# A change to a kernel

A Trainium2 kernel in raw Bass. Each change is traced through the code before it is run; then its result is given, and at the end why.

## The inputs

From the reference program:

~~~python
D_MODEL = 1024
BATCH = 1
SEQ = 256
DEPTH = 2
N_MIXERS = 2
N_HEADS = 16
HEAD_DIM = D_MODEL // N_HEADS
BLOCK_Q = 128
POOL_WINDOWS = (2, 4, 8, 16)
N_POOL_GROUPS = len(POOL_WINDOWS)
POOL_GROUP = D_MODEL // N_POOL_GROUPS
D_FF = 2816
PLE_DIM = 256
EPS = 1e-6
CHUNK = 64
Q_BLOCK = 128
ROPE_THETA = 10000.0
LN_EPS = 1e-5
RMS_EPS = 1e-6
DN_ALPHA = (2 * DEPTH) ** 0.25
DN_BETA = (8 * DEPTH) ** -0.25
N_MLA = (DEPTH + 1) // 2
N_DSA = DEPTH // 2
MLA_HEADS = 8
MLA_NOPE = 128
MLA_ROPE = 64
MLA_V = 128
MLA_Q_RANK = 384
MLA_KV_RANK = 256
MLA_IN = MLA_Q_RANK + MLA_KV_RANK + MLA_ROPE
DSA_HEADS = 8
DSA_HEAD_DIM = D_MODEL // DSA_HEADS
IDX_HEADS = 8
IDX_DIM = 64
DSA_TOPK_MAX = 256
DSA_HD = DSA_HEADS * DSA_HEAD_DIM
DSA_IN = 3 * DSA_HD + IDX_HEADS * IDX_DIM + IDX_DIM + IDX_HEADS
PEER_HEADS = 8
PEER_NKEYS = 128
PEER_EXPERTS = PEER_NKEYS * PEER_NKEYS
PEER_QDIM = 256
PEER_TOPK = 16
PEER_TOK_BLOCK = 128
_drawn_inputs = setup_inputs
def setup_inputs(seed=0):
    out = dict(first_inputs(seed))
    for name, value in second_inputs(seed + 1).items():
        if name != "x":
            out[name + "_2"] = value
    return out
def setup_inputs(seed=0):
    import zlib
    import numpy as np
    out = dict(_drawn_inputs(seed))
    spreads = {}
    factors = {'q_norm': 3.008,
     'k_norm': 3.19,
     'norm_ple': 3.528,
     'mla_q_norm_2': 8.0,
     'mla_kv_norm_2': 8.0}
    for name, (base, spread) in spreads.items():
        noise = np.random.default_rng([zlib.crc32(name.encode()), seed]).standard_normal(out[name].shape)
        drawn = base * np.exp(spread * noise) if base else spread * noise
        out[name] = __import__('jax').numpy.asarray(drawn.astype(out[name].dtype))
    for name, factor in factors.items():
        out[name] = (out[name] * factor).astype(out[name].dtype)
    return out
~~~

## The kernel

This version passes the check below. Parts that the changes do not touch are left out, as marked.

~~~python
import numpy as np
from contextlib import ExitStack, contextmanager
import concourse.bass as bass
from concourse import mybir
F32 = mybir.dt.float32
F32R = mybir.dt.float32r
U32 = mybir.dt.uint32
ALU = mybir.AluOpType
ACT = mybir.ActivationFunctionType
AX_X = mybir.AxisListType.X
P = 128
# ... lines 12 to 17 stand in the diff
FC = D_FF // P
HEADS, HD = 16, 64
WINDOWS = (2, 4, 8, 16)
EPS, LN_EPS = 1e-6, 1e-5
ALPHA = (2 * DEPTH) ** 0.25
# ... lines 23 to 26 left out
NK = 128
K16 = 16
UNIT = 1024
RAW, SPLIT = 6, 4
# ... lines 31 to 37 left out
IDENT, IOTA, HALF, ONE, QG, KG, G_MLA = 0, 128, 256, 257, 258, 259, 260
G_NORM = 265
G_LN = G_NORM + 8 * KD
N_CONST = G_LN + 2 * DEPTH * 2 * KD
ARENA = NK * T
A_Q, A_K, A_V, A_QT, A_KT = 0, 2048, 4096, 6144, 8192
# ... lines 44 to 47 left out
A_XN, A_SQ = 28672, 30720
A_POOLC, A_SCALE = 10240, 12288
# ... lines 50 to 77 left out
    at = 0
    for part, count in unit_plan():
# ... lines 80 to 85 left out
DOWN_1, UP_1 = unit_at("down", 1), unit_at("up", 1)
# ... lines 87 to 93 stand in the diff
ROW_RING, DIAG_RING, GROUP = 9, 8, 2
# ... lines 95 to 113 left out
class Tally:
    def __init__(self, eng, start=()):
        self.eng, self.at, self.step, self.i = eng, dict(start), {}, None
# ... lines 117 to 119 left out
    def after(self, sem, n=1):
        self.at[sem.name] = self.at.get(sem.name, 0) + n
        return self.value(sem)
    skip = after
# ... lines 124 to 126 left out
        self.step = {s.name: n for s, n in steps}
# ... lines 128 to 134 left out
        self.i, self.step = None, {}
def program(nc, stream, x_in_dram, consts, stickc, poolc, scalec, ropec, lnc, subkeys, out):
    with ExitStack() as ctx:
# ... lines 138 to 153 left out
        def sem(name):
            return ctx.enter_context(nc.semaphore(name))
        x = sb("x", [P, TB, D])
        w_hi = sb("w_hi", [P, SPLIT, UNIT], F32R)
        cst = sb("cst", [P, N_CONST])
        zero = sb("zero", [1, P], F32R)
        small = sb("small", [P, 96])
# ... lines 161 to 165 left out
        ps = ctx.enter_context(nc.psum_tensor("ps", [P, 8, 512], F32))
        landed = [sem(f"landed{s}") for s in range(RAW)]
# ... lines 168 to 180 stand in the diff
        turned = sem("turned")
# ... lines 182 to 225 left out
        relay_out = [sem(f"relay_out{s}") for s in range(RELAY_OUT)]
# ... lines 227 to 237 left out
        ident = cst[:, IDENT:IDENT + P]
        iota = cst[:, IOTA:IOTA + P]
        def area(at, n):
            return arena[:, at:at + n]
        def tok(at, n):
            return area(at, TB * n).rearrange("p (b n) -> p b n", b=TB)
        def blk(at, n, w=T):
# ... lines 245 to 251 stand in the diff
        silu, prod = blk(A_FFN, 2), blk(A_FFN + 2 * T, 2)
        keep = arena[:, :].rearrange("p (c t) -> p c t", t=T)
        stay, logw = blk(A_STAY, HEADS, PAIR), blk(A_LOGW, HEADS, PAIR)
        sigma = tok(A_Q, D)
        ln_g, ln_b = pad[:, 0:D], pad[:, D:2 * D]
        N_PAIRS = HEADS // 2
        near = pad[:, 0:HOT * 4 * NK].rearrange("p (s n) -> p s n", n=NK)
        gate_cells = nc.dram_tensor("gate_cells", [NK * NK * T, 1], F32)
        token = sb("token", [P, TB])
        cell, experts = hot[:, 0, :].bitcast(U32), hot[:, 1, :]
        both_rows = nc.dram_tensor("both_rows", [NK * NK, 2 * D], F32)
# ... lines 263 to 268 stand in the diff
            u = Q_EARLY + n
            return [] if n % 2 or u >= 2 * H2 else [v for v in (u, u + 1) if v < 2 * H2]
# ... lines 271 to 290 stand in the diff
                pool.tensor_tensor(small[:, dst:dst + n], small[:, src:src + n],
                                   cst[:, HALF:HALF + 1].broadcast_to([P, n]), ALU.pow).then_inc(rstd_ready, 1)
# ... lines 293 to 300 stand in the diff
                    s = (first + n) % RELAY_IN
                    if n >= RELAY_IN:
                        pool.wait_ge(relay_turned, first + n - RELAY_IN + 1)
                    pool.dma_start(area(A_RELAY_IN + UNIT * s, UNIT),
                                   stream[DOWN_1 + first + n]).then_inc(relay_in[s], 16)
                for n in range(RELAY_IN):
                    load(n)
                for n in range(PER_FFN):
                    s = (first + n) % RELAY_OUT
                    pool.wait_ge(relay_turned, first + n + 1)
                    for a in range(4):
                        rows = both_rows[P * (first + n):P * (first + n) + P, T * a:T * a + T]
                        pool.dma_start(rows.rearrange("(c r) k -> r c k", r=32),
                                       arena[32 * a:32 * a + 32, A_RELAY_OUT + UNIT * s:A_RELAY_OUT + UNIT * s + UNIT]
# ... lines 315 to 322 stand in the diff
                for n in range(half * part, half * part + half):
# ... lines 324 to 334 left out
            def load_gates(copies):
                rows = gate_cells.rearrange("(c i t) o -> c i (t o)", c=NK, i=NK)
                for b in range(TB):
                    pool.wait_ge(scattered[b], 16 * PICKS // TB)
                for c in range(NK):
                    if c >= GATE_RING:
                        pool.wait_ge(weighted, c - GATE_RING + 1)
                    pool.dma_start(hot[:, c % GATE_RING, :], rows[c]).then_inc(gates_in[c % GATE_RING], 16)
                    copy_up(copies[len(copies) * c // NK:len(copies) * (c + 1) // NK])
            def copy_up(units):
                for n in units:
                    if n >= 2:
                        pool.wait_ge(up_copied[n % 2], 16 * (n // 2))
                    pool.dma_start(both_rows[P * n:P * n + P, D:2 * D], stream[UP_1 + n]).then_inc(up_copied[n % 2], 16)
# ... lines 349 to 371 left out
            for i in range(DEPTH):
                norm()
# ... lines 374 to 379 stand in the diff
                    pool.dma_start(area(A_POOLC, 2048), poolc).then_inc(pool_in, 16)
                    pool.dma_start(area(A_SCALE, D), scalec).then_inc(pool_in, 16)
                if i == 0:
                    power(32, 64, 32)
                    power(32, 64, 32)
                    pool.wait_ge(stick_in, t.after(stick_in, 16))
                    stick_breaking()
                x_changed()
                norm()
# ... lines 389 to 394 stand in the diff
                x_changed()
            for i in range(DEPTH):
                at = M_ROPE if i == 0 else S_ROPE
                pool.dma_start(area(at, ROPE_COLS), ropec).then_inc(rope_in, 16)
                pool.dma_start(pad[:, :], lnc[2 * i]).then_inc(ln_in, 16)
# ... lines 400 to 402 left out
                else:
# ... lines 404 to 421 stand in the diff
            units = [0]
            def step(ins):
                ins.then_inc(act_step, 1)
                act.wait_ge(act_step, t.after(act_step))
            def split(n=1):
                for _ in range(n):
                    u = units[0]
                    units[0] += 1
                    act.wait_ge(landed[u % RAW], t.after(landed[u % RAW], 16))
                    free = t.after(unit_used)
                    if u >= SPLIT:
                        act.wait_ge(unit_used, free)
# ... lines 434 to 449 stand in the diff
                    if gain is None:
                        ins = act.activation(act_hi[:, 2 * b:2 * b + 2, :], ps[:, 4 + b, :], ACT.Copy)
                    else:
                        for k in (2 * b, 2 * b + 1):
                            ins = act.activation(act_hi[:, k, :], ps[:, 4 + b, (k % 2) * T:(k % 2) * T + T],
                                                 ACT.Copy, scale=cst[:, gain + k:gain + k + 1])
                    ins.then_inc(turned_hi, 1)
            def turned_ln(n):
                for b in range(4):
                    act.wait_ge(turned, t.after(turned))
# ... lines 460 to 466 left out
            def keep_turned(dst, banks, gain=1.0):
                for n, b in enumerate(banks):
                    act.wait_ge(turned, t.after(turned))
                    act.activation(dst[:, 512 * n:512 * n + 512], ps[:, b, :], ACT.Copy,
                                   scale=gain).then_inc(turned_kept, 1)
            def product_done():
                act.wait_ge(unit_used, t.value(unit_used))
            def keep_acc(dst, s, n=D, func=ACT.Copy):
                product_done()
# ... lines 476 to 497 stand in the diff
                    group = range(first, first + STICK_GROUP)
# ... lines 499 to 504 left out
                    for p in group:
                        m = ln[:, 2 * (p % 4):2 * (p % 4) + 2, :]
                        act.activation(m, m, ACT.Ln, bias=cst[:, ONE:ONE + 1]).then_inc(ln_done, 1)
# ... lines 508 to 517 left out
            def attention(sm_at, pt_at):
                sm, pT = blk(sm_at, H2, PAIR), blk(pt_at, H2, PAIR)
                for n in range(H2 + 2):
                    if n < H2:
                        act.wait_ge(max_ready, t.after(max_ready))
                        for b, (lo, hi) in enumerate(((0, P), (P, PAIR))):
                            ins = act.activation(sm[:, n, lo:hi], sm[:, n, lo:hi], ACT.Exp,
                                                 bias=stats[:, 2 * n + b:2 * n + b + 1],
                                                 accum_out=stats[:, 16 + 2 * n + b:17 + 2 * n + b])
# ... lines 527 to 532 left out
            def layer_norm():
                for b in range(TB):
                    act.wait_ge(mean_ready, t.after(mean_ready))
                    act.activation(sq[:, b, :], x[:, b, :], ACT.Square,
                                   bias=small[:, 12 + b:13 + b],
                                   accum_out=small[:, 10 + b:11 + b]).then_inc(stat_ready, 1)
            def exp_gates(n, at):
                act.wait_ge(best_ready, t.after(best_ready))
                e = gates[:, at:at + K16]
                act.activation(e, e, ACT.Exp, bias=stats[:, n:n + 1],
                               accum_out=stats[:, 16 + n:17 + n]).then_inc(gates_exp, 1)
# ... lines 544 to 549 left out
            def gathered():
# ... lines 551 to 569 left out
                for n in range(ITEMS):
# ... lines 571 to 584 left out
                    if n + 2 < ITEMS:
# ... lines 586 to 602 stand in the diff
                    split(KD)
                    keep_acc(v_tok, 0)
# ... lines 605 to 626 stand in the diff
                    c_tok = tok(M_C, 704)
                    split(KD)
                    product_done()
                    for b in range(TB):
                        ins = act.activation(c_tok[:, b, :], acc(0, 704)[:, b, :], ACT.Copy)
                    ins.then_inc(acc_kept, 1)
                    act.wait_ge(acc_kept, KEPT_MLA)
                    for c, (lo, hi) in enumerate(((0, Q_RANK), (Q_RANK, Q_RANK + KV_RANK))):
                        for b in range(TB):
                            ins = act.activation(sq[:, b, lo:hi], c_tok[:, b, lo:hi], ACT.Square,
                                                 accum_out=small[:, 8 + 2 * c + b:9 + 2 * c + b])
                    ins.then_inc(stat_ready, 1)
                    for b in range(3):
                        act.wait_ge(turned, t.after(turned))
# ... lines 641 to 730 left out
        def _(dve):
            t = Tally(dve)
            units = [0]
            relayed = [0]
            def step(ins):
                ins.then_inc(dve_step, 1)
                dve.wait_ge(dve_step, t.after(dve_step))
            def split(n=1):
                for _ in range(n):
                    u = units[0]
                    units[0] += 1
                    dve.wait_ge(hi_done, t.after(hi_done))
                    dve.tensor_tensor(w_lo[:, u % RAW, :], raw[:, u % RAW, :],
# ... lines 744 to 753 stand in the diff
                    if gain is None:
# ... lines 755 to 762 left out
            def low_with_gain(k, src, gain):
                return dve.scalar_tensor_tensor(act_lo[:, k, :], src, cst[:, gain + k:gain + k + 1],
                                                act_hi[:, k, :].bitcast(F32), ALU.mult, ALU.subtract)
            def turned_ln():
                for b in range(4):
# ... lines 768 to 785 stand in the diff
                    if n >= RELAY_OUT:
                        dve.wait_ge(relay_out[n % RELAY_OUT], 64 * (n // RELAY_OUT))
                    dve.transpose(area(A_RELAY_OUT + UNIT * (n % RELAY_OUT), UNIT)
                                  .rearrange("p (c k s) -> p c k s", c=4, k=KD),
                                  area(A_RELAY_IN + UNIT * (n % RELAY_IN), UNIT)
                                  .rearrange("p (k c r) -> p c k r", k=KD, c=4)).then_inc(relay_turned, 1)
                def relays(c):
# ... lines 793 to 816 stand in the diff
                flat = rows.rearrange("p b n -> p (b n)")
                sqf = sq.rearrange("p b n -> p (b n)")
                step(dve.tensor_tensor(sqf, flat, flat, ALU.mult))
                split()
                step(dve.tensor_reduce(small[:, 32:64], sqf.rearrange("p (h d) -> p h d", d=HD), AX_X, ALU.add))
                dve.tensor_scalar(small[:, 32:64], small[:, 32:64], scale, eps, ALU.mult,
                                  ALU.add).then_inc(var_ready, 1)
                split(4)
                dve.wait_ge(rstd_ready, t.after(rstd_ready))
                heads = flat.rearrange("p (h d) -> p h d", d=HD)
                dve.tensor_tensor(heads, heads, small[:, 64:96].unsqueeze(2).broadcast_to([P, 32, HD]),
                                  ALU.mult).then_inc(rows_ready, 1)
# ... lines 829 to 833 left out
            def stick_breaking():
# ... lines 835 to 840 left out
                for p in range(N_PAIRS):
# ... lines 842 to 846 left out
                    dve.scalar_tensor_tensor(soft[:, s, :], z, 0.0, ln[:, r, :], ALU.max,
                                             ALU.add).then_inc(soft_done, 1)
# ... lines 849 to 896 left out
            def layer_norm(rows=False):
                if rows:
                    dve.wait_ge(up_used, PICKS)
                else:
                    product_done(1)
                for b in range(TB):
                    step(dve.scalar_tensor_tensor(x[:, b, :], x[:, b, :], ALPHA, acc(0)[:, b, :], ALU.mult,
                                                  ALU.add, accum_out=small[:, 8 + b:9 + b]))
                    dve.tensor_scalar(small[:, 12 + b:13 + b], small[:, 8 + b:9 + b], -1.0 / D, None,
# ... lines 906 to 915 stand in the diff
                dve.wait_ge(ln_in, t.after(ln_in, 16))
                for b in range(TB):
                    xb = x[:, b, :]
                    step(dve.tensor_tensor(xb, xb, ln_g, ALU.mult))
# ... lines 920 to 930 stand in the diff
                    head_norm(k_tok, 1.0 / HD, EPS)
# ... lines 932 to 964 stand in the diff
                    split(KD)
                    dve.wait_ge(acc_kept, t.after(acc_kept))
                    dve.wait_ge(rope_in, t.after(rope_in, 16))
# ... lines 968 to 973 left out
                    dve.wait_ge(stat_ready, t.after(stat_ready))
                    dve.tensor_scalar(small[:, 0:2], small[:, 8:10], 1.0 / Q_RANK, EPS, ALU.mult, ALU.add)
                    dve.tensor_scalar(small[:, 2:4], small[:, 10:12], 1.0 / KV_RANK, EPS, ALU.mult,
                                      ALU.add).then_inc(var_ready, 1)
                    dve.wait_ge(rstd_ready, t.after(rstd_ready))
# ... lines 979 to 982 left out
                    ins.then_inc(rows_ready, 1)
# ... lines 984 to 990 left out
                    rope(heads_of(M_ROT, H2, ROPE), heads_of(M_QR, H2, ROPE), heads_of(M_RA, H2, ROPE),
                         heads_of(M_RB, H2, ROPE), tables, 32).then_inc(rows_ready, 1)
# ... lines 993 to 997 left out
                else:
# ... lines 999 to 1037 left out
                    rope(heads_of(S_KROT, H2, P), heads_of(A_K, H2, P), heads_of(S_RA, H2, P),
                         heads_of(S_RB, H2, P), wide, 64).then_inc(rows_ready, 1)
# ... lines 1040 to 1047 left out
                    t.skip(acc_kept)
                    step(dve.tensor_scalar(sel, work, TAKEN / 2, NEG, ALU.is_gt, ALU.mult))
                    attention(S_SM, sel, P ** -0.5)
# ... lines 1051 to 1056 stand in the diff
                eq = pad[:, X_P0:X_P0 + 2 * T].rearrange("p (k a) -> p k a", a=K16)
# ... lines 1058 to 1108 left out
                def decode(n):
                    step(dve.tensor_tensor(eq, i16.unsqueeze(1).broadcast_to([P, 2 * K16, K16]),
                                           ab_f.unsqueeze(2).broadcast_to([P, 2 * K16, K16]), ALU.is_equal))
                    for f in range(2):
                        half = eq[:, K16 * f:K16 * f + K16, :]
# ... lines 1114 to 1130 left out
                def merge(n, half):
                    mine, h, b = picks_of(n), n // TB, n % TB
                    first = slice(column(b), column(b) + K16 * h)
# ... lines 1134 to 1150 left out
                    if half and h:
                        dve.tensor_tensor(weights[:, mine], gates[:, mine], sums, ALU.add).then_inc(value_ready, 1)
# ... lines 1153 to 1160 left out
                def rows_gathered():
                    def weigh(g):
                        dve.wait_ge(gelu_done, g + 1)
# ... lines 1164 to 1170 stand in the diff
                    step(ins)
                    def dot(p, b):
                        dve.wait_ge(row_in[p % ROW_RING], 16 * (p // ROW_RING + 1))
                        dve.scalar_tensor_tensor(
                            row[:, p % ROW_RING, 0:D], row[:, p % ROW_RING, 0:D], 1.0, x_rows[:, b, :], ALU.mult, ALU.mult,
                            accum_out=dots[:, p:p + 1]).then_inc(dot_done, 1)
# ... lines 1177 to 1200 left out
                step(dve.scalar_tensor_tensor(p1[:, 0:P], ident, 1.0, iota, ALU.mult, ALU.mult,
                                              accum_out=token[:, 0:1]))
# ... lines 1203 to 1221 left out
                for c in range(NK - RING):
                    split()
                    if c + RING + 2 < NK:
                        weigh_chunk(c + RING + 2)
# ... lines 1226 to 1231 stand in the diff
            t = Tally(pe)
# ... lines 1233 to 1237 left out
            def mm3(dst, lhs, rhs, first, last, **kw):
                pe.matmul(dst, lhs[0], rhs[0], start=first, stop=False, **kw)
                pe.matmul(dst, lhs[0], rhs[1], start=False, stop=False, **kw)
                return pe.matmul(dst, lhs[1], rhs[0], start=False, stop=last, **kw)
            def w(s, lo, n):
# ... lines 1243 to 1249 stand in the diff
                    s = unit()
                    for b in range(TB):
                        lhs = a(at + k, P * b, P)
                        for lo in range(0, n, 512):
# ... lines 1254 to 1259 stand in the diff
            def turn(blocks, bank):
                for n, src in enumerate(blocks):
                    for b in range(TB):
                        ins = pe.transpose(ps[:, bank, T * n + P * b:T * n + P * b + P], src[:, b, :], ident)
                ins.then_inc(turned, 1)
# ... lines 1265 to 1284 stand in the diff
                              start=True, stop=False, skip_group_check=True)
            def ffn():
                def features(dst, fresh=False):
# ... lines 1288 to 1293 left out
                def gate_up(s, fresh=False):
                    features(ps[:, 4 + s, 0:T], fresh).then_inc(unit_used, 1)
                    features(ps[:, 4 + s, T:2 * T]).then_inc(unit_used, 1)
                def down(s, last=False):
                    pe.wait_ge(h_lo_ready, t.after(h_lo_ready))
# ... lines 1299 to 1307 stand in the diff
                with t.loop(5, [(lo_done, 12), (h_lo_ready, 4)]):
# ... lines 1309 to 1314 left out
            def stick_breaking():
# ... lines 1316 to 1318 left out
                pe.wait_ge(stick_in, 16)
# ... lines 1320 to 1390 left out
            pe.wait_ge(consts_in, 16)
            for i in range(DEPTH):
# ... lines 1393 to 1395 left out
                if i == 0:
# ... lines 1397 to 1401 left out
                    pe.wait_ge(rows_ready, t.after(rows_ready))
                    turn_rows(q_tok, range(4, 8))
                    pe.wait_ge(acc_kept, t.after(acc_kept))
# ... lines 1405 to 1411 stand in the diff
                    pe.wait_ge(pool_in, t.after(pool_in, 32))
                    mats = area(A_POOLC, 2048).rearrange("p (g b t) -> p g b t", g=4, b=TB)
                    for bank in range(4):
                        for n in range(2):
                            c = slice(P * (2 * bank + n), P * (2 * bank + n) + P)
                            dst = ps[:, 4 + bank, T * n:T * n + T]
# ... lines 1418 to 1420 left out
                        ins.then_inc(turned, 1)
                    pe.wait_ge(act_ready, t.after(act_ready, 4))
                    s0, s1 = unit(), unit()
                    for b in range(TB):
                        for g in range(4):
# ... lines 1426 to 1431 stand in the diff
                norm()
                rows(0, KD)
                sp_, s0, s1 = unit(), unit(), unit()
# ... lines 1435 to 1448 stand in the diff
                if i == 0:
                    c_tok, krd = tok(M_C, 704), tok(M_KRD, P)
                    rows(0, KD, 704)
                    pe.wait_ge(rows_ready, t.after(rows_ready))
# ... lines 1453 to 1481 left out
                    pe.wait_ge(rows_ready, t.after(rows_ready))
# ... lines 1483 to 1610 left out
def _columns(w, chunk=P):
# ... lines 1612 to 1689 left out
def _shape_tables():
# ... lines 1691 to 1704 left out
    for at, dim in ((0, ROPE), (512, P)):
        inv = np.float32(10000.0) ** (-np.arange(0, dim, 2, dtype=np.float32) / np.float32(dim))
        ang = np.arange(T, dtype=np.float32)[:, None] * inv[None, :].astype(np.float32)
        half = dim // 2
# ... lines 1709 to 1711 left out
    chunk = np.arange(T) // 64
# ... lines 1713 to 1741 left out
~~~

## The check

Each version is built for the chip and then run in the instruction-level simulator with its race detector on. The run must end, and the outputs must be finite and agree with the reference within bounds. A version can fail by a data race, a semaphore race, a deadlock, NaN or inf, wrong values, a read of memory that it has not written, or a refusal by the build. The simulator fills memory that was never written with NaN and refuses most reads of bytes that still belong to an earlier tile.

## Change 1, to the kernel above

~~~diff
--- before.py
+++ after.py
@@ -12,6 +12,8 @@
 D = 1024
 T = 256
 TB = T // P
+HALVES = 2
+PARTS = TB * HALVES
 KD = D // P
 DEPTH = 2
 D_FF = 2816
@@ -87,7 +89,7 @@
 N_MAIN = DOWN_1
 RELAY_IN, RELAY_OUT = 6, 6
 A_RELAY_IN, A_RELAY_OUT = 0, 6144
-RELAY_PLAN = [2] + [2, 1] * 9 + [1, 2] + [0]
+RELAY_PLAN = [2] + [2, 1] * 10 + [0]
 PER_FFN = sum(RELAY_PLAN)
 ITEMS = TB * H2
 PICKS = ITEMS * K16
@@ -168,13 +170,15 @@
         hi_done = sem("hi_done")
         lo_done = sem("lo_done")
         unit_used = sem("unit_used")
-        x_in, consts_in, stick_in, pool_in, rope_in, ln_in, subkeys_in = (
-            sem(n) for n in ("x_in", "consts_in", "stick_in", "pool_in", "rope_in", "ln_in", "subkeys_in"))
+        x_in = [sem(f"x_in{b}") for b in range(TB)]
+        consts_in, stick_in, pool_in, rope_in, ln_in, subkeys_in = (
+            sem(n) for n in ("consts_in", "stick_in", "pool_in", "rope_in", "ln_in", "subkeys_in"))
         act_step = sem("act_step")
         dve_step = sem("dve_step")
         x_ready = sem("x_ready")
         stat_ready = sem("stat_ready")
         mean_ready = sem("mean_ready")
+        part_done = sem("part_done")
         var_ready = sem("var_ready")
         rstd_ready = sem("rstd_ready")
         rows_ready = sem("rows_ready")
@@ -245,7 +249,7 @@
             return area(at, n * w).rearrange("p (k t) -> p k t", k=n)
         def acc(s, n=D):
             return ps[:, 4 * s:4 * s + 4, :].rearrange("p (b h) c -> p b (h c)", b=TB)[:, :, 0:n]
-        diag, sq = tok(A_XN, P), tok(A_SQ, D)
+        sq = tok(A_SQ, D)
         xT = blk(A_XN, KD)
         q_tok, k_tok, v_tok = tok(A_Q, D), tok(A_K, D), tok(A_V, D)
         qT, kT = blk(A_QT, KD), blk(A_KT, KD)
@@ -263,6 +267,8 @@
         index = area(E_INDEX, PICKS).bitcast(U32)
         dots, gelus, gates, weights = (hot[:, n, :] for n in range(4))
         diags, row = blk(E_DIAG, DIAG_RING, NK), blk(E_ROWS, ROW_RING, 2 * D)
+        def half(h):
+            return slice(D // HALVES * h, D // HALVES * h + D // HALVES)
         def column(n):
             return PICKS // TB * (n % TB) + K16 * (n // TB)
         def item_units(n):
@@ -271,20 +277,21 @@
         block = ctx.enter_context(nc.Block())
         @block.sync
         def _(sp):
-            sp.dma_start(x[:, :, :], x_in_dram.rearrange("(b p) d -> p b d", b=TB)).then_inc(x_in, 16)
+            for b in range(TB):
+                sp.dma_start(x[:, b, :], x_in_dram[P * b:P * b + P, :]).then_inc(x_in[b], 16)
+            sp.dma_start(cst[:, :], consts).then_inc(consts_in, 16)
             for u in range(RAW):
                 sp.dma_start(raw[:, u, :], stream[u]).then_inc(landed[u], 16)
             with sp.Fori(1, -(-N_MAIN // RAW)) as i:
                 for s in range(RAW):
                     sp.wait_ge(unit_used, i * RAW + (s - RAW + 1))
                     sp.dma_start(raw[:, s, :], stream[i * RAW + s]).then_inc(landed[s], 16)
-            sp.wait_ge(x_ready, TB * (4 * DEPTH + 2 * DEPTH))
+            sp.wait_ge(x_ready, PARTS * 4 * DEPTH + TB * 2 * DEPTH)
             sp.dma_start(out.rearrange("(b p) d -> p b d", b=TB), x[:, :, :]).then_inc(out_done, 16)
             sp.wait_ge(out_done, 16)
         @block.gpsimd
         def _(pool):
             t = Tally(pool)
-            pool.dma_start(cst[:, :], consts).then_inc(consts_in, 16)
             pool.wait_ge(consts_in, 16)
             def power(src, dst, n):
                 pool.wait_ge(var_ready, t.after(var_ready))
@@ -293,8 +300,8 @@
             def norm():
                 for b in range(TB):
                     power(b, 16 + b, 1)
-            def x_changed():
-                pool.wait_ge(x_ready, t.after(x_ready, TB))
+            def x_changed(n=PARTS):
+                pool.wait_ge(x_ready, t.after(x_ready, n))
             def relay(f):
                 first = f * PER_FFN
                 def load(n):
@@ -315,8 +322,9 @@
                                        .rearrange("r (c k) -> r c k", c=4)).then_inc(relay_out[s], 16)
                     if n + RELAY_IN < PER_FFN:
                         load(n + RELAY_IN)
+            def relayed(f):
                 for s in range(RELAY_OUT):
-                    pool.wait_ge(relay_out[s], 64 * len(range(s, first + PER_FFN, RELAY_OUT)))
+                    pool.wait_ge(relay_out[s], 64 * len(range(s, (f + 1) * PER_FFN, RELAY_OUT)))
             def blank(part):
                 cells = gate_cells.rearrange("(n p f) o -> n p (f o)", p=P, f=4 * T)
                 half = NK * NK * T // (P * 4 * T) // DEPTH
@@ -374,6 +382,7 @@
                 relay(2 * i)
                 x_changed()
                 norm()
+                relayed(2 * i)
                 if i == 0:
                     pool.dma_start(area(A_STICKC, STICK_COLS), stickc).then_inc(stick_in, 16)
                 else:
@@ -389,6 +398,7 @@
                 relay(2 * i + 1)
                 x_changed()
                 norm()
+                relayed(2 * i + 1)
                 if i == 0:
                     pool.wait_ge(blank_ready, 1)
                 blank(i)
@@ -404,18 +414,18 @@
                     copy_up(range(COPIES_MLA + COPIES_UP, NK))
                 norm()
                 pool.dma_start(area(E_SK, 2048), subkeys[i]).then_inc(subkeys_in, 16)
-                x_changed()
+                x_changed(TB)
                 if i == 1:
                     gather()
                     pool.dma_start(pad[:, :], lnc[2 * i + 1]).then_inc(ln_in, 16)
                     norm()
-                    x_changed()
+                    x_changed(TB)
                     continue
                 scatter_gates()
                 pool.dma_start(pad[:, :], lnc[2 * i + 1]).then_inc(ln_in, 16)
                 load_gates(range(COPIES_MLA, COPIES_MLA + COPIES_UP))
                 norm()
-                x_changed()
+                x_changed(TB)
         @block.scalar
         def _(act):
             t = Tally(act, {unit_used.name: -SPLIT})
@@ -434,16 +444,16 @@
                     act.activation(w_hi[:, u % SPLIT, :], raw[:, u % RAW, :], ACT.Copy).then_inc(hi_done, 1)
             def unit_steps(n):
                 return [(landed[s], 16 * n // RAW) for s in range(RAW)] + [(unit_used, n)]
-            def squares(pending=0, first=False):
+            def squares(first=False):
                 for b in range(TB):
-                    if first:
-                        act.wait_ge(x_in, 16)
-                    else:
-                        act.wait_ge(x_ready, t.after(x_ready))
-                    act.activation(sq[:, b, :], x[:, b, :], ACT.Square,
-                                   accum_out=small[:, 8 + b:9 + b]).then_inc(stat_ready, 1)
-                    if b < pending:
-                        split()
+                    for h in range(HALVES):
+                        if first:
+                            act.wait_ge(x_in[b], 16)
+                        else:
+                            act.wait_ge(x_ready, t.after(x_ready))
+                        n = 8 + HALVES * b + h
+                        act.activation(sq[:, b, half(h)], x[:, b, half(h)], ACT.Square,
+                                       accum_out=small[:, n:n + 1]).then_inc(stat_ready, 1)
             def turned_high(gain=None, banks=4):
                 for b in range(banks):
                     act.wait_ge(turned, t.after(turned))
@@ -476,22 +486,29 @@
                 for b in range(TB):
                     ins = act.activation(dst[:, b, :], acc(s, n)[:, b, :], func)
                 ins.then_inc(acc_kept, 1)
-            def norm(g, pending=0, first=False):
-                squares(pending, first)
+            def relayed(f):
+                for s in range(RELAY_OUT):
+                    act.wait_ge(relay_out[s], 64 * len(range(s, (f + 1) * PER_FFN, RELAY_OUT)))
+            def norm(g, pending, first=False):
+                squares(first)
+                split()
+                if first:
+                    act.wait_ge(consts_in, 16)
                 turned_high(G_NORM + KD * g)
+                split(pending - 1)
             def ffn():
-                def chunk(s, units_after=1):
+                def chunk(s, units_after=1, last=False):
                     act.wait_ge(unit_used, t.value(unit_used) + units_after)
                     act.activation(silu[:, s, :], ps[:, 4 + s, 0:T], ACT.Silu).then_inc(silu_done, 1)
                     split()
                     act.wait_ge(h_ready, t.after(h_ready))
                     act.activation(h_hi[:, s, :], prod[:, s, :], ACT.Copy).then_inc(h_hi_ready, 1)
-                    split(2)
+                    split(1 if last else 2)
                 chunk(0, 2)
                 with t.loop(5, [(h_ready, 4)] + unit_steps(12)):
                     for j in range(4):
                         chunk((j + 1) % 2)
-                chunk(1)
+                chunk(1, last=True)
             def stick_breaking():
                 ln = blk(A_LN, 8, PAIR)
                 for first in range(0, N_PAIRS, STICK_GROUP):
@@ -586,17 +603,12 @@
                         exp_gates(n + 2, K16 * (n + 2))
                 diagonals(PICKS // GROUP - 1)
             for i in range(DEPTH):
-                if i == 0:
-                    squares(0, True)
-                    split(SPLIT)
-                    act.wait_ge(consts_in, 16)
-                    turned_high(G_NORM)
-                else:
-                    norm(4 * i, 2)
+                norm(4 * i, SPLIT if i == 0 else 3, i == 0)
                 ffn()
-                norm(4 * i + 1)
+                norm(4 * i + 1, 1)
                 if i == 0:
                     split(KD)
+                    relayed(2 * i)
                     keep_acc(q_tok, 0)
                     split(KD)
                     keep_acc(k_tok, 1)
@@ -605,22 +617,23 @@
                     keep_turned(area(A_QT, 2048), range(4, 8), cst[:, QG:QG + 1])
                     keep_turned(area(A_KT, 2048), range(4), cst[:, KG:KG + 1])
                     stick_breaking()
-                    split(KD)
+                    split(KD - 1)
                 else:
                     split(KD)
+                    relayed(2 * i)
                     keep_acc(q_tok, 0)
                     turned_high()
-                    split()
-                norm(4 * i + 2, i)
+                norm(4 * i + 2, 1 + i)
                 ffn()
-                norm(4 * i + 3)
+                norm(4 * i + 3, 1)
                 split(KD)
+                relayed(2 * i + 1)
                 keep_acc(sigma, 0, D, ACT.Sigmoid)
-                split(1 if i == 0 else 3)
-            t.skip(x_ready, TB)
+            t.skip(x_ready, PARTS)
             for i in range(DEPTH):
                 if i == 0:
                     turned_high()
+                    split(3)
                 else:
                     turned_ln(1)
                 if i == 0:
@@ -744,10 +757,10 @@
                                       w_hi[:, u % SPLIT, :].bitcast(F32), ALU.subtract).then_inc(lo_done, 1)
             def product_done(pending=0):
                 dve.wait_ge(unit_used, t.at[hi_done.name] + pending - SPLIT)
-            def variance(b, at, eps):
-                dve.wait_ge(stat_ready, t.after(stat_ready))
-                dve.tensor_scalar(small[:, b:b + 1], small[:, at + b:at + b + 1], 1.0 / D, eps, ALU.mult,
+            def inverse_root(b, squares, eps):
+                dve.tensor_scalar(small[:, b:b + 1], squares, 1.0 / D, eps, ALU.mult,
                                   ALU.add).then_inc(var_ready, 1)
+                dve.wait_ge(rstd_ready, t.after(rstd_ready))
             def turned_low(gain=None):
                 for b in range(4):
                     dve.wait_ge(turned_hi, t.after(turned_hi))
@@ -768,18 +781,26 @@
                     dve.wait_ge(turned_hi, t.after(turned_hi))
                     dve.tensor_tensor(act_lo[:, 2 * b:2 * b + 2, :], xT[:, 2 * b:2 * b + 2, :],
                                       act_hi[:, 2 * b:2 * b + 2, :].bitcast(F32), ALU.subtract).then_inc(act_ready, 1)
-            def norm(g, pending=0, late=0):
+            def norm(g, pending, first=False):
                 for b in range(TB):
-                    variance(b, 8, EPS)
-                    if b == 0 and pending == 1:
-                        split()
-                    dve.wait_ge(rstd_ready, t.after(rstd_ready))
-                    dve.tensor_scalar(diag[:, b, :], ident, small[:, 16 + b:17 + b], None,
-                                      ALU.mult).then_inc(rows_ready, 1)
-                    if b < pending and pending > 1:
-                        split()
-                split(max(0, pending - TB) + late)
+                    dve.wait_ge(stat_ready, t.after(stat_ready, HALVES))
+                    at = 8 + HALVES * b
+                    step(dve.tensor_tensor(small[:, at:at + 1], small[:, at:at + 1], small[:, at + 1:at + 2], ALU.add))
+                    inverse_root(b, small[:, at:at + 1], EPS)
+                    for h in range(HALVES):
+                        dve.tensor_scalar(sq[:, b, half(h)], x[:, b, half(h)], small[:, 16 + b:17 + b], None,
+                                          ALU.mult).then_inc(rows_ready, 1)
+                if first:
+                    dve.wait_ge(consts_in, 16)
+                    split()
                 turned_low(G_NORM + KD * g)
+                split(pending - first)
+            def part(n, pending):
+                if n < PARTS - 1:
+                    dve.wait_ge(part_done, t.after(part_done))
+                else:
+                    product_done(pending)
+                return n // HALVES, half(n % HALVES)
             def ffn():
                 def relay(n):
                     dve.wait_ge(relay_in[n % RELAY_IN], 16 * (n // RELAY_IN + 1))
@@ -793,24 +814,25 @@
                     for _ in range(RELAY_PLAN[c]):
                         relay(relayed[0])
                         relayed[0] += 1
-                def chunk(s, units_after=2):
+                def chunk(s, last=False):
                     dve.wait_ge(silu_done, t.after(silu_done))
                     dve.tensor_tensor(prod[:, s, :], silu[:, s, :], ps[:, 4 + s, T:2 * T],
                                       ALU.mult).then_inc(h_ready, 1)
-                    split()
+                    if not last:
+                        split()
                     dve.wait_ge(h_hi_ready, t.after(h_hi_ready))
                     dve.tensor_tensor(h_lo[:, s, :], prod[:, s, :], h_hi[:, s, :].bitcast(F32),
                                       ALU.subtract).then_inc(h_lo_ready, 1)
-                    split(units_after)
+                    split(1 if last else 2)
                 chunk(0)
                 relays(0)
                 for c in range(1, FC - 1):
                     chunk(c % 2)
                     relays(c)
-                chunk(1, 1)
-                product_done(1)
-                for b in range(TB):
-                    dve.scalar_tensor_tensor(x[:, b, :], acc(0)[:, b, :], 0.5, x[:, b, :], ALU.mult,
+                chunk(1, True)
+                for n in range(PARTS):
+                    b, c = part(n, 2)
+                    dve.scalar_tensor_tensor(x[:, b, c], acc(0)[:, b, c], 0.5, x[:, b, c], ALU.mult,
                                              ALU.add).then_inc(x_ready, 1)
             def head_norm(rows, scale, eps):
                 dve.wait_ge(acc_kept, t.after(acc_kept))
@@ -906,10 +928,8 @@
                                       ALU.mult).then_inc(mean_ready, 1)
                 dve.wait_ge(mean_ready, t.after(mean_ready, TB))
                 for b in range(TB):
-                    variance(b, 10, LN_EPS)
-                    if b == 0 and not rows:
-                        split()
-                    dve.wait_ge(rstd_ready, t.after(rstd_ready))
+                    dve.wait_ge(stat_ready, t.after(stat_ready))
+                    inverse_root(b, small[:, 10 + b:11 + b], LN_EPS)
                     dve.tensor_scalar(x[:, b, :], x[:, b, :], small[:, 12 + b:13 + b], small[:, 16 + b:17 + b],
                                       ALU.add, ALU.mult).then_inc(rows_ready, 1)
             def finish_x():
@@ -920,11 +940,10 @@
                     dve.tensor_tensor(xb, xb, ln_b, ALU.add).then_inc(x_ready, 1)
             step(dve.memset(zero[:, :].bitcast(F32), 0.0))
             dve.memset(hot[:, :, :], 0.0).then_inc(blank_ready, 1)
-            dve.wait_ge(consts_in, 16)
             for i in range(DEPTH):
-                norm(4 * i, 3 * i, SPLIT * (1 - i))
+                norm(4 * i, SPLIT if i == 0 else 3, i == 0)
                 ffn()
-                norm(4 * i + 1, 1)
+                norm(4 * i + 1, 2)
                 if i == 0:
                     split(KD)
                     head_norm(q_tok, 1.0, HD * EPS)
@@ -932,33 +951,34 @@
                     t.skip(acc_kept)
                     stick_breaking()
                     split(KD - 1)
-                    product_done(1)
-                    for b in range(TB):
-                        dve.tensor_tensor(x[:, b, :], acc(0)[:, b, :], x[:, b, :], ALU.add).then_inc(x_ready, 1)
+                    for n in range(PARTS):
+                        b, c = part(n, 1)
+                        dve.tensor_tensor(x[:, b, c], acc(0)[:, b, c], x[:, b, c], ALU.add).then_inc(x_ready, 1)
                 else:
                     split(KD)
                     t.skip(acc_kept)
                     turned_low()
                     dve.wait_ge(pool_in, t.after(pool_in, 32))
-                    product_done(2)
-                    for b in range(TB):
-                        step(dve.tensor_tensor(sq[:, b, :], acc(0)[:, b, :], area(A_SCALE, D), ALU.mult))
-                        dve.tensor_tensor(x[:, b, :], sq[:, b, :], x[:, b, :], ALU.add).then_inc(x_ready, 1)
-                norm(4 * i + 2, i + 1)
+                    for n in range(PARTS):
+                        b, c = part(n, 2)
+                        step(dve.tensor_tensor(sq[:, b, c], acc(0)[:, b, c], area(A_SCALE, D)[:, c], ALU.mult))
+                        dve.tensor_tensor(x[:, b, c], sq[:, b, c], x[:, b, c], ALU.add).then_inc(x_ready, 1)
+                norm(4 * i + 2, 1 + i)
                 ffn()
-                norm(4 * i + 3, 1)
+                norm(4 * i + 3, 2)
                 split(KD)
                 dve.wait_ge(acc_kept, t.after(acc_kept))
-                product_done(3)
-                for b in range(TB):
-                    step(dve.tensor_tensor(sq[:, b, :], acc(1)[:, b, :], sigma[:, b, :], ALU.mult))
-                    dve.tensor_tensor(x[:, b, :], sq[:, b, :], x[:, b, :], ALU.add).then_inc(x_ready, 1)
-            split(3)
+                for n in range(PARTS):
+                    b, c = part(n, 3)
+                    step(dve.tensor_tensor(sq[:, b, c], acc(1)[:, b, c], sigma[:, b, c], ALU.mult))
+                    dve.tensor_tensor(x[:, b, c], sq[:, b, c], x[:, b, c], ALU.add).then_inc(x_ready, 1)
             for i in range(DEPTH):
                 if i == 0:
                     turned_low()
+                    split(3)
                 else:
                     turned_ln()
+                    split()
                     finish_x()
                 if i == 0:
                     c_tok = tok(M_C, 704)
@@ -1051,6 +1071,7 @@
                 split(KD - 1)
                 layer_norm()
                 turned_ln()
+                split()
                 finish_x()
                 p1 = pad[:, X_P1:X_P1 + T]
                 ca, cb = pad[:, X_CA:X_CA + T], pad[:, X_CB:X_CB + T]
@@ -1164,7 +1185,7 @@
                         c = slice(GROUP * g, GROUP * g + GROUP)
                         dve.tensor_tensor(weights[:, c], gelus[:, c], gates[:, c], ALU.mult).then_inc(weight_ready, 1)
                     x_rows = tok(E_XP, D)
-                    dve.wait_ge(x_ready, TB * (4 * DEPTH + 3))
+                    dve.wait_ge(x_ready, PARTS * 4 * DEPTH + TB * 3)
                     for b in range(TB):
                         ins = dve.tensor_copy(x_rows[:, b, :].rearrange("p (a k s) -> p a k s", a=4, k=KD),
                                               x[:, b, :].rearrange("p (k a s) -> p a k s", k=KD, a=4))
@@ -1226,6 +1247,7 @@
                     chunk_low(c + RING)
                 split(RING - 1)
                 layer_norm()
+                split()
             finish_x()
         @block.tensor
         def _(pe):
@@ -1243,7 +1265,7 @@
                 return w_hi[:, s % SPLIT, lo:lo + n], w_lo[:, s % RAW, lo:lo + n]
             def a(k, lo=0, n=T):
                 return act_hi[:, k, lo:lo + n], act_lo[:, k, lo:lo + n]
-            def rows(set_, n_units, n=D, fresh=True, at=0, then={}):
+            def rows(set_, n_units, n=D, fresh=True, at=0, then={}, by_part=False):
                 for k in range(n_units):
                     if fresh and k % 2 == 0:
                         pe.wait_ge(act_ready, t.after(act_ready))
@@ -1254,6 +1276,8 @@
                             m = min(512, n - lo)
                             ins = mm3(ps[:, 4 * set_ + 2 * b + lo // 512, 0:m], lhs, w(s, lo, m), k == 0,
                                       k == n_units - 1)
+                            if by_part and k == n_units - 1 and (b, lo) != (TB - 1, 512):
+                                ins.then_inc(part_done, 1)
                     ins.then_inc(unit_used, 1)
                     if k in then:
                         then[k]()
@@ -1265,20 +1289,23 @@
             def turn_rows(src, banks):
                 for n, bank in enumerate(banks):
                     turn([src[:, :, P * k:P * k + P] for k in (2 * n, 2 * n + 1)], bank)
-            def turn_x(product=False):
+            def turn_x():
                 for b in range(TB):
                     pe.wait_ge(rows_ready, t.after(rows_ready))
                     for k in range(KD):
-                        dst = ps[:, 4 + k // 2, T * (k % 2) + P * b:T * (k % 2) + P * b + P]
-                        src = x[:, b, P * k:P * k + P]
-                        if product:
-                            ins = pe.matmul(dst, src, diag[:, b, :], start=True, stop=True)
-                        else:
-                            ins = pe.transpose(dst, src, ident)
+                        ins = pe.transpose(ps[:, 4 + k // 2, T * (k % 2) + P * b:T * (k % 2) + P * b + P],
+                                           x[:, b, P * k:P * k + P], ident)
                         if b == TB - 1 and k % 2:
                             ins.then_inc(turned, 1)
             def norm():
-                turn_x(True)
+                for b in range(TB):
+                    for k in range(KD):
+                        if k % (KD // HALVES) == 0:
+                            pe.wait_ge(rows_ready, t.after(rows_ready))
+                        ins = pe.transpose(ps[:, 4 + k // 2, T * (k % 2) + P * b:T * (k % 2) + P * b + P],
+                                           sq[:, b, P * k:P * k + P], ident)
+                        if b == TB - 1 and k % 2:
+                            ins.then_inc(turned, 1)
             def open_acc():
                 for b in range(4):
                     pe.matmul(ps[:, b, :], zero[0:1, :], zero[0:1, :].unsqueeze(1).broadcast_to([1, 4, P]),
@@ -1299,9 +1326,11 @@
                     slot = unit()
                     for b in range(TB):
                         lhs = h_hi[:, s, P * b:P * b + P], h_lo[:, s, P * b:P * b + P]
-                        for half in range(2):
-                            ins = mm3(ps[:, 2 * b + half, :], lhs, w(slot, 512 * half, 512), False, last,
+                        for h in range(HALVES):
+                            ins = mm3(ps[:, 2 * b + h, :], lhs, w(slot, 512 * h, 512), False, last,
                                       skip_group_check=True)
+                            if last and (b, h) != (TB - 1, HALVES - 1):
+                                ins.then_inc(part_done, 1)
                     ins.then_inc(unit_used, 1)
                 gate_up(0, True)
                 open_acc()
@@ -1405,7 +1434,7 @@
                     pe.wait_ge(rows_ready, t.after(rows_ready))
                     turn_rows(k_tok, range(4))
                     stick_breaking()
-                    rows(0, KD, fresh=False)
+                    rows(0, KD, fresh=False, by_part=True)
                 else:
                     rows(0, KD)
                     pe.wait_ge(acc_kept, t.after(acc_kept))
@@ -1426,6 +1455,8 @@
                             dst = ps[:, 2 * b + g // 2, T * (g % 2):T * (g % 2) + T]
                             mm3(dst, a(2 * g, P * b, P), w(s0, T * g, T), True, False)
                             ins = mm3(dst, a(2 * g + 1, P * b, P), w(s1, T * g, T), False, True)
+                            if g % 2 and (b, g) != (TB - 1, 3):
+                                ins.then_inc(part_done, 1)
                     ins.then_inc(unit_used, 2)
                 norm()
                 ffn()
@@ -1435,14 +1466,16 @@
                 for n, s in enumerate((s0, s1)):
                     for b in range(TB):
                         lhs = w(sp_, T * n + P * b, P)
-                        for half in range(2):
-                            ins = mm3(ps[:, 4 + 2 * b + half, :], lhs, w(s, 512 * half, 512), n == 0, n == 1)
+                        for h in range(HALVES):
+                            ins = mm3(ps[:, 4 + 2 * b + h, :], lhs, w(s, 512 * h, 512), n == 0, n == 1)
+                            if n and (b, h) != (TB - 1, HALVES - 1):
+                                ins.then_inc(part_done, 1)
                 ins.then_inc(unit_used, 3)
                 t.skip(acc_kept)
-            t.skip(x_ready, TB * (4 * DEPTH - 1))
+            t.skip(x_ready, PARTS * (4 * DEPTH - 1))
             for i in range(DEPTH):
                 if i == 0:
-                    pe.wait_ge(x_ready, t.after(x_ready, TB))
+                    pe.wait_ge(x_ready, t.after(x_ready, PARTS))
                     turn_rows(x, range(4, 8))
                 else:
                     turn_x()
~~~

### Trace

1. Hunks in order.
- Constants: HALVES=2, PARTS=4; RELAY_PLAN reshaped.
- Semaphores: x_in becomes a list of two; part_done is new. diag goes, and the normalised rows are written to sq.
- SP: x arrives in two DMAs, cst now arrives from SP, and the final x_ready count changes.
- Pool: x_changed(n); the relay_out wait moves into relayed(f).
- ACT: squares by halves, columns 8 to 11 of small; relayed; splits moved.
- DVE: inverse_root, norm by transposable rows, part(), residual adds by halves, splits moved in ffn, norms, layer_norm and at three later sites.
- PE: part_done increments in rows, down, pool and gate products; norm transposes sq.

2. RELAY_PLAN: old sum 2+27+3+0=32 over 22 entries; new 2+30+0=32 over 1+20+1=22, and FC=22. relays runs for c=0 to 20, giving all 32. PER_FFN is unchanged.

3. x_ready: each of the 8 mixer/FFN updates gives 4, so 32, and each layer norm's finish gives TB=2. SP waits for 4·8+2·4=40. The gather waits for 32+6=38, after three finishes. Pool takes x_changed() with 4 eight times and TB later. PE skips 4·7=28, then waits for 32. ACT consumes four per norm and skips the last 4. These agree.

4. Inputs. Does anything read cst before SP's DMA lands? Pool waits for consts_in before `power`, PE waits at its start, ACT waits before turned_high, and DVE waits before turned_low. DVE's earlier norm steps read x and small only, after stat_ready, which ACT raises after x_in[b]. For b=0, ACT writes columns 8 and 9; DVE waits for two increments and adds 9 into 8 through a step, then var_ready. For b=1 it is columns 10 and 11. Closed.

5. sq reuse: ACT's squares of (b,h) write sq before stat_ready; DVE overwrites the same half after both stat_ready increments. PE waits for rows_ready once per half (k=0 and k=4), four in total, matching DVE's four. The next squares follow a residual update gated by unit_used, after PE's transposes. Ordered.

6. part_done. In down(last), pairs (0,0), (0,1), (1,0) increment part_done and (1,1) raises unit_used: three increments. rows by_part: lo=0 and 512 for b=0, lo=0 for b=1: three. Pool product: g=1,3 for b=0 and g=1 for b=1: three. Gate product, n=1: three. `part` waits for three, then uses product_done. Each increment closes one bank (2b+h, in the gate product 4+2b+h), whose 512 columns are exactly half(h), so DVE reads a bank PE has left. Closed.

7. ACT units, first part. norm gives 4; ffn 3+60+2=65, total 69; norm(1,1) 70. Four rows products with the last split at KD-1 give 101, norm 102. ffn 167, norm 168, split(8) 176. norm(4,3) 179, ffn 244, norm 245, split 253, norm(6,2) 255, ffn 320, norm 321, split 329, then split(3) 332. The old code also reached 332.

8. DVE units, first part. norm 4; ffn 3+60+1=64, total 68; product_done(2) waits for 68+2-4=66, the 22·3 units of the FFN. norm(1,2) 70; 101 before the attention residual, product_done(1)=98=66+32. norm 102, ffn 166, wait 164; norm 168, split 176, product_done(3)=175=164+8+3. norm 179, ffn 243, wait 241; norm 245, split 253, product_done(2)=251. norm 255, ffn 319, wait 317; norm 321, split 329, wait 328; then split(3) 332. All agree with ACT but the totals after each FFN, which are one below ACT's.

9. DVE units around the layer norms. The removed lines in layer_norm are `if b == 0 and not rows: split()`, one unit per call without rows. What replaces them?
- After attention: `layer_norm()`, `turned_ln()`, `+ split()`, `finish_x()`. One removed, one added.
- At the foot of the expert section: `split(RING - 1)`, `layer_norm()`, `+ split()`. One removed, one added.
- At the head of the second loop for i=1: `turned_ln()`, `+ split()`, `finish_x()`. One added.

10. Which layer norm does the head of i=1 belong to? Pool sends i==1 to gather() and continue, and i==0 to scatter_gates and load_gates, so the chunk section with `chunk_low` is layer 0's. Its foot is followed directly by the head of i=1. Old count in that section: NK-RING in the loop, RING-1, and 1 in layer_norm: NK. New count: NK-RING + RING-1 + 1 at the foot = NK, then one more at the head: NK+1. The foot and the head both stand for the same removed split.

11. Does ACT gain a matching unit? Its hunk in this loop only moves `split(3)` into the i==0 branch; the `turned_ln(1)` line is unchanged, as are its left-out lines. ACT gains none. DVE is thus one unit ahead of its own plan through layer 1.

12. Following it. The extra split needs one more hi_done. It can be met at first, since PE can consume layer 1's first units after act_ready and ACT then splits onward. Let E be unit_used when layer 1's attention output product ends. Formerly DVE had split E+3 at `layer_norm()`, and product_done(1) waited for E+3+1-4=E. Now t.at[hi_done] is E+4, and the wait is for E+1.

13. Can unit E+1 be used? It belongs to the following product, the query product on the layer-normed x. PE needs turn_x, which waits for rows_ready from this layer_norm, and act_ready from turned_ln after it. DVE sits in product_done before either. ACT is waiting for mean_ready and PE for rows_ready. The cycle is closed: DVE waits for PE, PE for DVE. Left-out DVE lines cannot absorb it, since they are unchanged and balanced before.

14. Other moves. The relay_out waits move after norm in Pool and are added in ACT before keep_acc writes the arena; Pool's poolc load at 10240, overlapping the relay output 6144 to 12288, follows relayed. No failure shows there. SBUF growth is nil.

15. Forecast: the halves and part_done bookkeeping holds, and nothing found earlier in the run races. The surplus split at the head of i=1 is met on every schedule and leaves DVE waiting for a unit PE can only use after DVE proceeds. A hang in layer 1 is expected.

Verdict before the run: it deadlocks (chance of passing: 7 in 100).

### Result

The version deadlocked.

~~~text
DeadlockException: Deadlock detected!
simulate(): machine quiescent with 46 timeline(s) still parked — deadlock:
  core 0 I-11924: parked on SemWait { wait: SyncWait { sync_type: semaphore, id: 106, ant_name: Some("hi_done"), wait_mode: sem_ge_imm, wait_value: Some(650), wait_reg: None }, receive_overhead_ns: 7 }
  core 0 I-19261: parked on SemWait { wait: SyncWait { sync_type: semaphore, id: 147, ant_name: Some("relu_done"), wait_mode: sem_ge_imm, wait_value: Some(3), wait_reg: None }, receive_overhead_ns: 29 }
[cut]
~~~

## Trying a fix

Steps 9 to 11 hold: the wait for `hi_done` at 650 is a DVE `split`, likely ahead of ACT; `relu_done` at 3 is another timeline, and the rest is cut. One split must go. The foot's goes, since the head repeats the attention site's order.

~~~diff
--- before.py
+++ after.py
@@ -1248,5 +1248,4 @@
                 split(RING - 1)
                 layer_norm()
-                split()
             finish_x()
         @block.tensor
~~~

The chunk section and the next head together split NK units again, as before the change, so DVE asks for no unit that ACT has not planned. The old split stood before `rows_ready`, so its unit comes without DVE's turning; placing it after `turned_ln` closes no cycle. The risk is a fault later in layer 1, in the gather or the last norm, which this hang hid; the counts of `x_ready` there agree, so it weighs little. Chance of passing: 87 in 100.

The patched version passed the check.

The pass confirms that one DVE `split()` was surplus and that the head alone can carry it; the patched version was not run on a chip. The patch cures the fault and gives up only the `split()` that the change added at the foot: the unit is still split after `turned_ln()` at the head. The run does not show that keeping the foot and dropping the head would fail. That ACT gives the unit without DVE's turning rests partly on left-out ACT lines.

## Why change 1 failed

ACT raises `hi_done` once per unit and each DVE `split` waits for one more. The two engines may be a unit or so apart at one point, as 69 and 68 after the first FFN, but DVE must never ask for a unit that ACT can give only after DVE goes on. ACT may run only `SPLIT` = 4 units past `unit_used`, so a surplus DVE wait is met only while PE's progress frees slots and ACT's own program reaches its next `split`. Before the change, the single conditional `split()` inside `layer_norm()` kept the count. The change replaced the call at the end of layer 0 twice, at the foot of the expert section and at the head of layer 1, and ACT gained no unit there.

The rule comes from the code's own semaphore arithmetic. A chip, not run, would be harmed too: the Trainium skill's page on debugging hangs lists unsatisfiable semaphore waits as a usual cause.

The trace in hindsight. Steps 9 to 11 decided it and hold.

Step 13 names the wrong stopping place. "DVE sits in product_done" would be a wait on `unit_used`, but the printed DVE wait is on `hi_done`, so DVE stopped inside a `split`. Of the parked ACT and PE waits, PE's, on `relu_done`, is in the printed part of the message, and ACT's is not. Steps 12 and 13, and step 15's "is met on every schedule", rested on left-out lines.

Step 3's "ACT consumes four per norm" is false for the first norm, which waits for `x_in`: seven norms take 28, and the skip of 4 makes 32. Step 5's "gated by unit_used" holds only for the last of the four parts: `part` gates the first three on `part_done`. PE raises that after its transposes too, so the order it claims still stands.

The patched version's pass settles the doubts about `part_done`, `sq` reuse and the relay waits for the simulator only.

To carry over. When a change moves a `split()` out of a shared helper to its call sites, count the units per engine across the loop boundary. The foot of one pass and the head of the next may both replace the same call.
